# A change to a kernel

A Trainium2 kernel in raw Bass. Each change is traced through the code before it is run; then its result is given, and at the end why.

## The inputs

From the reference program:

~~~python
D_MODEL = 1024
BATCH = 1
SEQ = 1024
DEPTH = 1
DEC_BATCH = 8
DEC_SEQ = 8
PAST_LEN = 1024
PAGE_SIZE = 128
N_BRANCH = 3
BRANCH_W = 512
CONV_W = BRANCH_W
CONV_K = 31
HG_HEADS = 4
HG_DK = 128
HG_DV = 128
HG_CHUNK = 64
ATT_HEADS = 8
ATT_HD = 64
Q_BLOCK = 128
PEER_HEADS = 8
N_KEYS = 128
N_EXPERTS = N_KEYS * N_KEYS
PEER_DK = 256
PEER_TOPK = 16
PEER_BLOCK = 128
FORGET_BIAS_INIT = 3.0
EPS = 1e-6
GATE_FLOOR = 1e-20
MASK_VALUE = -1e30
IN_SIZES = (2 * CONV_W, HG_HEADS * HG_DK, HG_HEADS * HG_DK, HG_HEADS * HG_DV, HG_HEADS * HG_DV,
            ATT_HEADS * ATT_HD, ATT_HEADS * ATT_HD, ATT_HEADS * ATT_HD, ATT_HEADS, N_BRANCH * D_MODEL)
IN_COLS = sum(IN_SIZES)
kernel_name = 'hybrid_conv_hgrn2_fox_peer_step'
~~~

The reference program's inputs, by name, type and shape:

~~~text
x_prompt: float32 [1, 1024, 1024]
x_sample: float32 [8, 8, 1024]
cache_k: float32 [1, 80, 128, 8, 64]
cache_v: float32 [1, 80, 128, 8, 64]
cache_logf: float32 [1, 80, 128, 8]
state_conv: float32 [1, 8, 30, 512]
state_hgrn: float32 [1, 8, 4, 128, 128]
page_table: int32 [8, 8]
norm1_g: float32 [1, 1024]
w_in: float32 [1, 1024, 7688]
conv_dw: float32 [1, 31, 512]
conv_db: float32 [1, 512]
conv_ln_g: float32 [1, 512]
conv_ln_b: float32 [1, 512]
hg_lb_logits: float32 [1, 512]
hg_norm_g: float32 [1, 128]
att_fb: float32 [1, 8]
w_branch: float32 [1, 3, 512, 1024]
w_out: float32 [1, 1024, 1024]
norm2_g: float32 [1, 1024]
peer_wq: float32 [1, 1024, 2048]
peer_keys: float32 [1, 8, 2, 128, 128]
peer_u: float32 [1, 16384, 1024]
peer_v: float32 [1, 16384, 1024]
final_g: float32 [1024]
~~~

## The kernel

This version passes the check below. Parts that the changes do not touch are left out, as marked.

~~~python
from contextlib import ExitStack
import numpy as np
import concourse.bass as bass
from concourse import mybir
F32, I32, U32 = mybir.dt.float32, mybir.dt.int32, mybir.dt.uint32
ALU, ACT, AX = mybir.AluOpType, mybir.ActivationFunctionType, mybir.AxisListType
P = 128
D = 1024
KD = D // P
SEQ, DB, DT = 1024, 8, 8
NS = DB * DT
T = SEQ + NS
NT = 9
# ... lines 14 to 24 left out
def after(n):
    return n + 1
# ... lines 27 to 34 left out
    def __init__(self, nc, ctx, psum=None):
        self.nc, self.ctx, self.psum, self.banks, self.sems, self.start = nc, ctx, psum, 0, [], []
        ctx.callback(self.clear)
    def sb(self, name, shape, dt=F32):
        return self.ctx.enter_context(self.nc.sbuf_tensor(name, shape, dt))
    def bank(self, name, banks=1):
# ... lines 41 to 64 left out
def stage_norm(nc, io, keep):
    with ExitStack() as ctx:
# ... lines 67 to 72 left out
        consts, sumsq, std, recip, scaled, turned, stored = (
# ... lines 74 to 108 left out
        def _(pe):
            pe.wait_ge(consts, after(48))
            for t in range(NT):
                pe.wait_ge(scaled, after(t + 1))
                if t >= 4:
                    pe.wait_ge(stored, after(t - 3))
# ... lines 115 to 117 left out
def stage_hgrn(nc, io, keep):
    with ExitStack() as ctx:
# ... lines 120 to 129 left out
        at = [m.sb(f"h_at{u}", [P, P]) for u in range(2)]
# ... lines 131 to 156 left out
        def _(sp):
            sp.dma_start(reset[:, :], io["c_reset"].partition_broadcast(P)).then_inc(consts, 16)
            sp.dma_start(masks[:, :, :], io["c_levels"]).then_inc(consts, 16)
            sp.dma_start(batch[:, :], io["c_batch"]).then_inc(consts, 16)
            sp.dma_start(lb[:, 0, :], io["hg_lb"]).then_inc(consts, 16)
            sp.dma_start(gain[:, :], io["hg_norm"]).then_inc(consts, 16)
# ... lines 163 to 176 left out
        def _(pe):
            pe.wait_ge(pool_done, after(1))
            with pe.Fori(0, 4) as i:
# ... lines 180 to 198 left out
                def scores(t):
# ... lines 200 to 213 left out
                    pe.transpose(p_turn[0:n, 0:P], ke[:, cols], keep["ident"][:, :]).then_inc(turn, 1)
                scores(0)
                pe.wait_ge(v_ok, after(3 * i + 3))
                for t in range(NT):
                    n = P if t < NT - 1 else NS
                    if t < NT - 1:
# ... lines 220 to 229 left out
                        for c in range(2):
                            pe.wait_ge(st_ok, after(17 * i + 2 * t + c + 1))
                            pe.matmul(p_o[:, c * 64:c * 64 + 64], state[:, (2 * t + c) % 4, :], qe[:, t * P + c * 64:t * P + c * 64 + 64],
                                      start=False, stop=(c == 1), skip_group_check=True).then_inc((s0_used, o_ps)[c], 1)
# ... lines 234 to 253 left out
        def _(act):
            act.wait_ge(consts, after(80))
            with act.Fori(0, 4) as i:
                act.wait_ge(y_ok, after(i))
# ... lines 258 to 273 left out
                for c in range(3):
                    act.wait_ge(v_z, after(3 * i + c + 1))
                    if c < 2:
                        act.activation(v[:, 4 * c:4 * c + 4, :], pz[3 + c][:, :].rearrange("p (a n) -> p a n", a=4), ACT.Copy).then_inc(v_ok, 1)
                    else:
                        act.activation(v[0:NS, 8, :], pz[5][0:NS, 0:P], ACT.Copy).then_inc(v_ok, 1)
# ... lines 280 to 282 left out
                for t in range(NT):
# ... lines 284 to 287 left out
                    act.activation(keT[0:n, t % 2, :], p_turn[0:n, 0:P], ACT.Copy).then_inc(turned, 1)
                    act.wait_ge(o_ps, after(NT * i + t + 1))
                    act.activation(o[:, t * P:t * P + n], p_o[:, 0:n], ACT.Copy).then_inc(o_ok, 1)
# ... lines 291 to 297 left out
        def _(dve):
            lk = Link(dve, link)
            dve.wait_ge(consts, after(80))
# ... lines 301 to 309 left out
            with dve.Fori(0, 4) as i:
                dve.wait_ge(f_ok, after(3 * i + 3))
                dve.tensor_scalar(f[:, :], f[:, :], lb[:, 6, bass.ds(i, 1)], lb[:, 5, bass.ds(i, 1)], ALU.mult, ALU.add).then_inc(tmp_ok, 1)
                dve.wait_ge(tmp_ok, after(2 * i + 1))
                dve.tensor_scalar(lf[:, :], f[:, :], 1e-20, None, ALU.max).then_inc(fm_ok, 1)
                dve.tensor_scalar(k[:, :], f[:, :], -1.0, 1.0, ALU.mult, ALU.add).then_inc(k_ok, 1)
                dve.wait_ge(lf_ok, after(i + 1))
                dve.tensor_tensor_scan(b[:, :], reset[:, :], lf[:, :], 0.0, ALU.mult, ALU.add).then_inc(b_ok, 1)
# ... lines 318 to 342 left out
                def pick(t):
# ... lines 344 to 352 left out
                    dve.tensor_reduce(at[t % 2][0:n, 0:n], picked[0:n, first:, 0:n].rearrange("p l t -> p t l"), AX.X, ALU.add).then_inc(at_ok, 1)
                pick(0)
                for t in range(NT):
                    if t < NT - 1:
                        for c in range(2):
# ... lines 358 to 364 left out
                            dve.scalar_tensor_tensor(state[:, (2 * t + c + 1) % 4, :], state[:, (2 * t + c) % 4, :], decay[:, end:end + 1],
                                                     p_ds[c][:, 0:P], ALU.mult, ALU.add).then_inc(st_ok, 1)
                        pick(t + 1)
                    else:
                        dve.wait_ge(v_ok, after(3 * i + 3))
# ... lines 370 to 389 left out
                last.then_inc(y_ok, 1)
RING = 6
HEADS, TOPK = 8, 16
EXPERTS = HEADS * TOPK
# ... lines 394 to 408 left out
    def wait(self, back=0):
# ... lines 410 to 418 left out
class Plan:
    def __init__(self, g, start, conv, merge, tap, out, query):
        self.g, self.start, self.tap = g, start, tap
        self.tiles = [(j, 3 * g + j, P if 3 * g + j < 8 else NS) for j in range(3)]
# ... lines 423 to 425 left out
        self.units, self.at = [], start
# ... lines 427 to 446 left out
        self.at = max(self.at, self.one("L", 1).slot + 8)
# ... lines 448 to 464 left out
    def add(self, kind, n, step):
# ... lines 466 to 474 left out
        self.tiles = 3 if g < 2 else 2
# ... lines 476 to 500 left out
PLAN0, PLAN1 = Plan(0, START + 20, 10, 8, 20, 5, 4), Plan(1, FOX1.end, 4, 3, 12, 3, 3)
SAMPLE = PLAN1.end + 6
FOX2 = FoxPlan(2, SAMPLE + DB * BATCH + 14, 7, 3)
FOXES, PLANS = (FOX0, FOX1, FOX2), (PLAN0, PLAN1, Plan(2, FOX2.end, 4, 3, 11, 3, 2))
# ... lines 505 to 510 stand in the diff
    first = CHOOSE.get(t, 14)
    return slots_to(max(t - 1, 0)) + first + (at - 14) * (118 - first) // 104
def stage_experts(nc, io, keep):
    with ExitStack() as ctx:
        m = Place(nc, ctx, keep["psum"])
        ident, xT, branch, groups = keep["ident"], keep["xT"], keep["branch"], keep["groups"]
        ring = m.sb("p_ring", [P, RING, 2 * D])
# ... lines 518 to 530 stand in the diff
        tmp = m.sb("t_tmp", [P, 6 * GW])
        th, qT, s_ev = ([tmp[:, (2 * x + u) * GW:(2 * x + u + 1) * GW] for u in range(2)] for x in range(3))
        tails, taps, ln, mean_w = m.sb("c_tails", [P, 4, HALO]), m.sb("c_taps", [P, 4, CONV_K + 1]), m.sb("c_ln", [P, 2, 4]), m.sb("c_mean_w", [P, P])
        acc = [m.bank(f"p_acc{u}", 2) for u in range(2)]
# ... lines 535 to 537 left out
        scratch = [ring[:, :, :].rearrange("p r n -> p (r n)"), groups[0], groups[1]]
# ... lines 539 to 545 left out
        hT, hx = xT, groups[2][0:NS, 16 * 320:16 * 320 + D].rearrange("p (k n) -> p k n", k=KD)
# ... lines 547 to 556 left out
        lfc, c_all = tmp[0:64, 0:W], tmp[0:64, W:2 * W + NS]
        nmax, rsum, rinv = m.sb("g_nmax", [P, 1]), m.sb("g_rsum", [P, 1]), m.sb("g_rinv", [P, 1])
        sps = m.psum[:, 2048:2048 + W + NS]
        po, pt_new = m.psum[:, 3136:3264], m.psum[:, 3264:3392]
# ... lines 561 to 567 stand in the diff
        e1 = kbias = cand[:, :, :, :].rearrange("p a b c -> p (a b c)")[:, 0:T]
        lf = groups[2][:, 5120:5120 + T]
        def fox_parts(plan):
            g, n, keys = plan.g, plan.full, plan.off + plan.full
# ... lines 572 to 577 left out
            cuts = [flat[:, at + sum(sizes[:x]):at + sum(sizes[:x + 1])] for x in range(13)]
# ... lines 579 to 585 left out
        row_loaded = [m.sem(f"p_row_loaded{n}") for n in range(RING)]
        w_loaded = [m.sem(f"t_w_loaded{u}") for u in range(3)]
        (x_loaded, s_loaded, h_loaded, halo_loaded) = (m.sem("p_" + x + "_loaded") for x in "x s h halo".split())
        xnb_loaded = [m.sem(f"p_xnb_loaded{u}") for u in range(2)]
        k_loaded, v_loaded = [m.sem(f"g_k{u}_loaded") for u in range(2)], m.sem("g_v_loaded")
        lf_loaded = [m.sem(f"g_lf_loaded{n}") for n in range(PAGES)]
# ... lines 592 to 600 stand in the diff
        (mean_set, tanh_ok, glu_ok, c_link, tails_ps, tail_ok, mean_ps, cen_ok, sq_ok, var_ps, std_ok, rec_ok, nrm_ok, sw_ok) = (
            m.sem("c_" + x) for x in "mean_set tanh_ok glu_ok c_link tails_ps tail_ok mean_ps cen_ok sq_ok var_ps std_ok rec_ok nrm_ok sw_ok".split())
        (idx_tmp, lf_ok, zeroed, c_ok, cn_ok, bk_ok, bq0, bq_ok, qr_ok, sc_ps, max_ok, exp_ok, ri_ok, diag_ok, ta_ps, tb_ps, ta_ok, tb_ok, tn_ok,
         pv, o_ok) = (
            m.sem("g_" + x) for x in (
                "idx_tmp lf_ok zeroed c_ok cn_ok bk_ok bq0 bq_ok qr_ok sc_ps max_ok exp_ok ri_ok diag_ok ta_ps tb_ps ta_ok tb_ok tn_ok pv o_ok").split())
        fw_loaded = [m.sem(f"f_w{u}_loaded") for u in range(3)]
        (af_loaded, fk_loaded, fvl_loaded, fc_loaded) = (m.sem("f_" + x + "_loaded") for x in "af k v c".split())
        (f_consts, af_z, af_ok, e1_ok, lf_ok2, cs_ok, kbias_ok, lft, lft_ok, cs_stored, f_stored, fq_z, fk_z, fv_z, fq_ok, fk_ok, fv_ok,
         fkt_ps, fkt_ok, fbq_ok, fs_ps, fmax, fexp, fri, fdiag, fta_ps, ftb_ps, fta_ok, ftb_ok, fpv, fo_ok, new_ok, knew_ok) = (
            m.sem("f_" + x) for x in (
                "consts af_z af_ok e1_ok lf_ok cs_ok kbias_ok lft lft_ok cs_stored stored q_z k_z v_z q_ok k_ok v_ok kt_ps kt_ok bq_ok "
                "s_ps max exp ri diag ta_ps tb_ps ta_ok tb_ok pv o_ok new_ok knew_ok").split())
# ... lines 614 to 618 left out
        def chunk_of(plan, unit):
            return FIRST[plan.g] + sum(2 if x.kind == "C" else 1 for x in plan.filled[:unit.z])
# ... lines 621 to 648 left out
        def released(sp, k):
            g = sum(k >= x for x in BASES[1:])
# ... lines 651 to 679 left out
        def fox_stores(g, i):
            return (0, 30, 50)[g] + (7, 5, 2)[g] * i + (2 if g == 0 and i else 0)
        def fox_sp(sp, plan):
# ... lines 683 to 692 left out
            else:
# ... lines 694 to 698 left out
                sp.wait_ge(f_stored, after(16 * fox_stores(g, 0)))
# ... lines 700 to 703 left out
            for i in range(4):
# ... lines 705 to 723 left out
                if g < 2:
                    for hh in range(2):
                        sp.dma_start(io["kT_scratch"][i * P + hh * 64:i * P + hh * 64 + 64, off:end], kf[hh][own[hh], off:end]).then_inc(f_stored, 16)
                    sp.dma_start(io["v_scratch"].rearrange("(t p) c -> p t c", p=P)[:, 3 * g:3 * g + nt, rows(i)],
                                 vf[:, 3 * g:3 * g + nt, :]).then_inc(f_stored, 16)
                for src, name in ((vf[:, 3 * g:3 * g + nt, :], "new_v"), (kt[:, 0:nt, :], "new_k")):
                    sp.dma_start(io[name + "_prompt"].rearrange("a b (t p) h d -> p (a b t) (h d)", p=P)[:, 3 * g:3 * g + nt, rows(i)],
                                 src).then_inc(f_stored, 16)
                if g == 0:
                    for src, name in ((v_new[:, rows(i)], "new_v"), (k_tok_s[:, rows(i)], "new_k")):
                        sp.dma_start(io[name + "_sample"].rearrange("a b t h d -> (a b t) (h d)")[:, rows(i)], src).then_inc(f_stored, 16)
                if g == 0 and i == 0:
                    sp.wait_ge(lft_ok, after(2))
                    with nc.allow_non_contiguous_dma(reason="8 values per token"):
                        sp.dma_start(io["new_logf_prompt"].rearrange("a b (t p) h -> p (a b t) (h)", p=P), lf_tok[:, 0:8, :]).then_inc(f_stored, 16)
                        sp.dma_start(io["new_logf_sample"].rearrange("a b t h -> (a b t) h"), lf_tok[0:NS, 8, :]).then_inc(f_stored, 16)
# ... lines 740 to 805 left out
        def fox_pe(pe, plan):
# ... lines 807 to 809 left out
            def scores(i, n):
# ... lines 811 to 826 left out
                pe.matmul(wide[:, t * P:(t + 1) * P], ident[:, :], causal[:, :], start=False, stop=True,
                          skip_group_check=True).then_inc(fs_ps, 1)
            def turn(i, n, half):
# ... lines 830 to 840 left out
                last.then_inc((fta_ps, ftb_ps)[half], 1)
# ... lines 842 to 877 left out
        def fox_act(act, plan):
# ... lines 879 to 881 left out
            def turned(i, n, half):
# ... lines 883 to 885 left out
                act.wait_ge((fta_ps, ftb_ps)[half], after((u, plan.long_before(i, n))[half] + 1))
                act.wait_ge(fpv, after(max(u - (1 if plan.twice else 0), 0)))
                end = (t + 1) * P
                if half == 0:
                    act.activation(ptf[x][:, 0:min(end, 512)], pb[2][:, 0:min(end, 512)], ACT.Copy).then_inc(fta_ok, 1)
                else:
                    act.activation(ptf[x][:, 512:end], pb[2][:, 0:end - 512], ACT.Copy).then_inc(ftb_ok, 1)
# ... lines 893 to 901 left out
            if g == 0:
# ... lines 903 to 910 left out
                act.activation(e1[:, :], e1[:, :], ACT.Exp, scale=-1.0).then_inc(e1_ok, 1)
                act.wait_ge(e1_ok, after(2))
                act.activation(e1[:, :], e1[:, :], ACT.Ln, bias=1.0).then_inc(e1_ok, 1)
            for i in range(4):
# ... lines 915 to 917 left out
                if g == 0:
                    act.activation(q_new[:, i, :], pb[0][:, GW:GW + NS], ACT.Copy, scale=0.125).then_inc(new_ok, 1)
# ... lines 920 to 925 left out
                act.wait_ge(f_stored, after(16 * fox_stores(g, i)))
                if g == 0:
                    act.activation(v_new[:, rows(i)], pb[2][0:NS, 3 * P:4 * P], ACT.Copy).then_inc(new_ok, 1)
                act.activation(vf[:, 3 * g:3 * g + nt, :], pb[2][:, 0:full].rearrange("p (t c) -> p t c", t=nt), ACT.Copy).then_inc(fv_ok, 1)
                if g == 0 and i == 0:
                    act.wait_ge(lft, after(1))
                    act.activation(lf_tok[:, 0:8, :], banks[0][3].rearrange("p (t h) -> p t h", t=8)[:, :, 0:8], ACT.Copy).then_inc(lft_ok, 1)
                    act.activation(lf_tok[0:NS, 8, :], banks[0][0][0:NS, 0:8], ACT.Copy).then_inc(lft_ok, 1)
# ... lines 934 to 952 left out
        def fox_dve(dve, plan):
# ... lines 954 to 961 left out
            def shares(i, n):
# ... lines 963 to 968 left out
                dve.tensor_scalar(df[x], ident[:, :], frinv[:, x:x + 1], None, ALU.mult).then_inc(fdiag, 1)
# ... lines 970 to 973 left out
            if g == 0:
# ... lines 975 to 985 left out
                dve.tensor_scalar(kbias[:, :], cs[:, :], row_coef[:, 0:1], row_coef[:, 1:2], ALU.mult, ALU.add).then_inc(kbias_ok, 1)
# ... lines 987 to 990 left out
            for i in range(4):
# ... lines 992 to 1002 left out
                dve.wait_ge(f_stored, after(16 * fox_stores(g, i)))
# ... lines 1004 to 1034 left out
        def trunk_sp(sp, plan):
            g = plan.g
            if g == 2:
                for i in range(2):
                    yield plan.start - 2
                    sp.wait_ge(fo_ok, after(32))
                    sp.wait_ge(f_stored, after(16 * 58))
# ... lines 1042 to 1102 left out
        def units_pe(pe, plan):
            g, n = plan.g, plan.width
            for unit in plan.units:
# ... lines 1106 to 1136 left out
                elif unit.kind == "T":
# ... lines 1138 to 1142 left out
                    pe.transpose(gate[0:NS, P:2 * P], glu_s, ident[:, :]).then_inc(tails_ps, 1)
# ... lines 1144 to 1207 left out
        def units_act(act, plan):
            g, n = plan.g, plan.width
            for unit in plan.units:
                if unit.kind in "CM":
# ... lines 1212 to 1218 left out
                    if unit.kind == "M":
                        act.activation(out, banks[g][unit.gate][:, 0:n], ACT.Tanh, scale=0.5).then_inc(th_ok, 1)
                    else:
                        act.activation(out, banks[g][unit.gate][:, 0:n], ACT.Tanh, scale=0.5).then_inc(tanh_ok, 1)
                        act.wait_ge(tanh_ok, after(4 * g + unit.n + 1))
                        act.activation(out, out, ACT.Copy, scale=0.5, bias=0.5).then_inc(th_ok, 1)
                elif unit.kind == "T":
# ... lines 1226 to 1228 left out
                    act.activation(tail_s[:, unit.n * P:(unit.n + 1) * P], banks[g][unit.gate][0:NS, P:2 * P], ACT.Copy).then_inc(tail_ok, 1)
# ... lines 1230 to 1237 left out
        def swish_act(act, plan):
            g = plan.g
            yield plan.one("L", 1).slot + 6
            if g == 0:
                act.wait_ge(consts, after(16 * CONSTS))
            act.wait_ge(nrm_ok, after(g + 1))
            for i in range(4):
                act.activation(branch[g][:, i, :], branch[g][:, i, :], ACT.Silu, scale=ln[:, 0, i:i + 1], bias=ln[:, 1, i:i + 1]).then_inc(sw_ok, 1)
        def rest_act(act, plan):
            g, n = plan.g, plan.width
            def turned(j, t, nj):
                yield plan.norm + 3 * j + 8
                act.wait_ge(xt_ps, after(3 * g + j + 1))
                act.activation(xnT[g][:, :, j * P:j * P + nj], pairs[g][j % 2].rearrange("p (k n) -> p k n", k=KD)[:, :, 0:nj], ACT.Copy).then_inc(xt_ok, 1)
            for j, t, nj in plan.tiles:
# ... lines 1253 to 1260 left out
                act.activation(stat[0:nj, j, 1:2], stat[0:nj, j, 0:1], ACT.Sqrt, scale=1.0 / D, bias=keep["eps"][0:nj, 0:1]).then_inc(sd_ok, 1)
# ... lines 1262 to 1264 left out
            def s_copy(c):
# ... lines 1266 to 1271 left out
                if first:
                    act.activation(s[:, c, :], banks[g][2 + c % 2][:, 0:P], ACT.Copy).then_inc(s_part, 1)
                if plan.full < GW:
                    act.activation(s_ev[c % 2][0:NS, 2 * P:GW], banks[g][2 + c % 2][0:NS, 2 * P:GW], ACT.Copy).then_inc(s_part, 1)
                act.activation(s_ev[c % 2][:, first:plan.full], banks[g][2 + c % 2][:, first:plan.full], ACT.Copy).then_inc(s_ok, 1)
            for c in range(16):
# ... lines 1278 to 1280 left out
                act.activation(qT[c % 2][:, 0:n], banks[g][c % 2][:, 0:n], ACT.Copy).then_inc(q_ok, 1)
# ... lines 1282 to 1284 left out
        def units_dve(dve, ch, plan):
            g, n = plan.g, plan.width
            for unit in plan.of("M"):
# ... lines 1288 to 1294 left out
                if nb == 1:
                    dve.scalar_tensor_tensor(to, gate, 1.0, value, ALU.add, ALU.mult).then_inc(mg_ok, 1)
                else:
# ... lines 1298 to 1300 left out
                    dve.tensor_tensor(to, to, gate, ALU.add).then_inc(mg_ok, 1)
        def conv_ops(g):
            return (0, 132, 264, 524)[g]
        def conv_dve(dve, ch, plan):
            g, n, full = plan.g, plan.width, plan.full
            for i in range(4):
# ... lines 1307 to 1309 left out
                if i == 0 and g:
                    dve.wait_ge(h_stored, after(16 * 3 * g))
                    dve.wait_ge(f_stored, after(16 * (50, 58)[g - 1]))
# ... lines 1313 to 1334 left out
                if g == 0 and i == 0:
                    dve.wait_ge(consts, after(16 * CONSTS))
# ... lines 1337 to 1358 left out
        def rest_dve(dve, plan):
            g, n = plan.g, plan.width
            for cc in range(8):
# ... lines 1362 to 1365 left out
                if plan.full < GW:
                    to = hx[0:NS, cc, :]
                    dve.scalar_tensor_tensor(to, banks[g][cc % 4][0:NS, 2 * P:GW], 0.5, to, ALU.mult, ALU.add).then_inc(res_part, 1)
                to = hT[g][:, cc, 0:plan.full]
                dve.scalar_tensor_tensor(to, banks[g][cc % 4][:, 0:plan.full], 0.5, to, ALU.mult, ALU.add).then_inc(res_ok, 1)
            for j, t, nj in plan.tiles:
                yield plan.norm + 3 * j + 3
                if g == 0 and j == 0:
                    dve.wait_ge(consts, after(16 * CONSTS))
# ... lines 1375 to 1379 left out
        def choose_sp(sp, t, u):
# ... lines 1381 to 1385 left out
            if t >= 2:
                sp.wait_ge(dot_ok, after(slots_to(t - 1)))
            sp.dma_start(xn[:, u, :], io["xn_scratch"][t * P:(t + 1) * P, :]).then_inc(xnb_loaded[u], 16)
            if t:
                yield choose_at(t, 12)
                if t >= 2:
                    sp.wait_ge(acc_ps, after(t - 1))
                for half in range(2):
                    sp.wait_ge(s_stored[half], after(16 * s_stored_by(g, 16)))
                sp.wait_ge(idx_ok, after(t))
# ... lines 1396 to 1409 left out
            ch.wait()
            ch(dve.max_index(ind[:, 8:16], val[:, 8:16], values))
            yield
        def choose_dve(dve, ch, t, u):
# ... lines 1414 to 1419 stand in the diff
                if t == 0:
                    dve.wait_ge(s_part, after(c + 1))
                for n, _ in enumerate(top16(dve, ch, s[:, c, :], sv[:, c, :], si[:, c, :])):
                    yield choose_at(t, 14 + (5 * c + n + 1) * 50 // 80)
# ... lines 1424 to 1426 left out
            ch(dve.tensor_tensor(cand[:, :, :, :], pairs[:, :, 0, :].unsqueeze(3).broadcast_to(shape),
                                 pairs[:, :, 1, :].unsqueeze(2).broadcast_to(shape), ALU.add))
            yield choose_at(t, 66)
            for hd in range(HEADS):
                for n, _ in enumerate(top16(dve, ch, cand[:, hd, :, :].rearrange("p a b -> p (a b)"), top[:, hd, :], pos[:, hd, :])):
                    yield choose_at(t, 66 + (5 * hd + n + 1) * 24 // 40)
            for half in range(2):
                yield choose_at(t, 91 + 8 * half)
                ch.wait()
                if half == 0:
# ... lines 1437 to 1442 left out
                yield choose_at(t, 93 + 8 * half)
# ... lines 1444 to 1446 left out
                yield choose_at(t, 95 + 8 * half)
                of_half = si_f[:, :, :].rearrange("p (h s) k -> p h s k", s=2)[:, :, half, :]
                ch.wait()
                ch(dve.tensor_tensor(cand[:, :, :, :], cand[:, :, :, :], of_half.unsqueeze(2).broadcast_to(shape), ALU.mult))
                yield choose_at(t, 97 + 8 * half)
                ch.wait()
                ch(dve.tensor_reduce(e_f[:, half, :, :], cand[:, :, :, :], AX.X, ALU.add))
            yield choose_at(t, 107)
            ch.wait()
            ch(dve.scalar_tensor_tensor(e_f[:, 0, :, :], e_f[:, 0, :, :], float(P), e_f[:, 1, :, :], ALU.mult, ALU.add))
            ch.wait()
            dve.tensor_copy(idx[:, u, :].rearrange("p (h k) -> p h k", h=HEADS), e_f[:, 0, :, :]).then_inc(idx_ok, 1)
            wv = w[:, u, :].rearrange("p (h k) -> p h k", h=HEADS)
            dve.tensor_tensor(wv, top[:, :, :], top[:, :, 0:1].broadcast_to([P, HEADS, TOPK]), ALU.subtract).then_inc(wd_ok, 1)
            yield choose_at(t, 113)
            dve.wait_ge(we_ok, after(t + 1))
            dve.tensor_reduce(wsum[:, :, :], wv, AX.X, ALU.add).then_inc(w_ok, 1)
            dve.wait_ge(w_ok, after(3 * t + 1))
            dve.reciprocal(wsum[:, :, :], wsum[:, :, :]).then_inc(w_ok, 1)
            dve.wait_ge(w_ok, after(3 * t + 2))
            dve.tensor_tensor(wv, wv, wsum[:, :, :].broadcast_to([P, HEADS, TOPK]), ALU.mult).then_inc(w_ok, 1)
            if t == 8:
                dve.wait_ge(idx_ok, after(t + 1))
                dve.wait_ge(w_ok, after(3 * t + 3))
                for x in (idx, w):
                    dve.tensor_copy(x[NS:P, u, 0:EXPERTS // 2], x[NS:P, u, EXPERTS // 2:EXPERTS]).then_inc(halved, 1)
        def choose_act(act, t, u):
            yield choose_at(t, 110)
            act.wait_ge(wd_ok, after(t + 1))
            act.activation(w[:, u, :], w[:, u, :], ACT.Exp).then_inc(we_ok, 1)
        def finish_sp(sp, t, u, n):
            base = slots_to(t + 1)
# ... lines 1479 to 1486 stand in the diff
            sp.dma_start(y, hbuf[0:n, :]).then_inc(stored, 16)
# ... lines 1488 to 1494 stand in the diff
            act.activation(hbuf[0:n, :], acc[u][0:n, :], ACT.Square, accum_out=stat_f[0:n, 0:1]).then_inc(fss, 1)
            act.wait_ge(fss, after(t + 1))
            act.activation(stat_f[0:n, 1:2], stat_f[0:n, 0:1], ACT.Sqrt, scale=1.0 / D, bias=keep["eps"][0:n, 0:1]).then_inc(fsd, 1)
        def finish_pe(pe, t, u, n):
            yield slots_to(t + 1) + 7
# ... lines 1500 to 1507 stand in the diff
                                     start=False, stop=(k % 4 == 3 and part == P // n - 1), is_transpose=True, skip_group_check=True)
            last.then_inc(acc_ps, 1)
        def finish_dve(dve, t, u, n):
            yield slots_to(t + 1) + 13
            dve.wait_ge(fsd, after(t + 1))
            dve.reciprocal(stat_f[0:n, 1:2], stat_f[0:n, 1:2]).then_inc(frs, 1)
            dve.wait_ge(frs, after(t + 1))
            dve.scalar_tensor_tensor(hbuf[0:n, :], acc[u][0:n, :], stat_f[0:n, 1:2], gain_f[0:n, :], ALU.mult, ALU.mult).then_inc(y_ok, 1)
# ... lines 1516 to 1552 left out
        def sample_pe(pe):
            for b in range(DB):
# ... lines 1555 to 1579 left out
                for half in range(2):
                    yield at + 12 + half
                    pe.wait_ge(diag_ok, after(b + 1))
                    pe.wait_ge(*((tb_ok, after(b)), (ta_ok, after(b + 1)))[half])
# ... lines 1584 to 1588 left out
                    last.then_inc((ta_ps, tb_ps)[half], 1)
# ... lines 1590 to 1605 left out
        def sample_act(act):
            for b in range(DB):
# ... lines 1608 to 1613 left out
                for half in range(2):
                    yield at + 13 + half
                    act.wait_ge((ta_ps, tb_ps)[half], after(b + 1))
                    act.wait_ge(pv, after(b))
                    act.activation(pT[:, 4 * half:4 * half + 4, :], pb[3].rearrange("p (n r) -> p n r", n=4), ACT.Copy).then_inc((ta_ok, tb_ok)[half], 1)
                act.activation(pT[0:NS, 8, :], pt_new[0:NS, :], ACT.Copy).then_inc(tn_ok, 1)
        def sample_dve(dve):
            for b in range(DB):
# ... lines 1622 to 1631 left out
                dve.tensor_scalar(diag, ident[:, :], rinv[:, 0:1], None, ALU.mult).then_inc(diag_ok, 1)
# ... lines 1633 to 1640 left out
        def prepare(dve, b):
# ... lines 1642 to 1652 left out
            dve.tensor_tensor_scan(c_all[:, 0:W], ones[0:64, 0:1].broadcast_to([64, W]), lfc, 0.0, ALU.mult, ALU.add).then_inc(c_ok, 1)
            dve.wait_ge(c_ok, after(b + 1))
            dve.tensor_scalar(c_all[:, W:W + NS], c_new[:, :], c_all[:, W - 1:W], None, ALU.add).then_inc(cn_ok, 1)
# ... lines 1656 to 1661 left out
            dve.tensor_tensor(bias_q, bias_q, sel[:, 0, :], ALU.add).then_inc(bk_ok, 1)
            yield at
            dve.wait_ge(bk_ok, after(b + 1))
            dve.tensor_scalar(c_all, c_all, row_coef[0:64, 0:1], row_coef[0:64, 1:2], ALU.mult, ALU.add).then_inc(bq_ok, 1)
# ... lines 1666 to 1668 left out
        def _(sp):
            first = [Pace(fox_sp(sp, FOX0)), Pace(trunk_sp(sp, PLANS[0]))]
            for dst, src in ((gain2, "norm2_g"), (gain_f, "final_g"), (pages, "page_table")):
                sp.dma_start(dst[:, :], io[src].partition_broadcast(P)).then_inc(consts, 16)
            for dst, src in ((iota, "c_iota16"), (taps, "conv_taps"), (ln, "conv_ln"), (lane, "c_lane"), (sel, "c_sel"), (mask_new, "c_mask")):
                sp.dma_start(dst[:], io[src]).then_inc(consts, 16)
# ... lines 1675 to 1678 left out
            Pace(choose_sp(sp, 0, 0)).to(EXPERTS)
            trunk = [Pace(fox_sp(sp, FOX1)), Pace(trunk_sp(sp, PLANS[1])), Pace(sample_sp(sp)), Pace(fox_sp(sp, FOX2)), Pace(trunk_sp(sp, PLANS[2]))]
            ends = []
            for t, u, n, slots in tiles():
                work = trunk + ends + ([Pace(choose_sp(sp, t + 1, 1 - u))] if t < 8 else [])
                for c in range(slots):
                    for x in work:
                        x.to(slots_to(t) + c)
                ends = [Pace(finish_sp(sp, t, u, n))]
            ends[0].to(slots_to(9) + EXPERTS)
            sp.wait_ge(stored, after(16 * TILES))
            sp.wait_ge(tails_stored, after(16 * (2 + DB)))
            sp.wait_ge(f_stored, after(16 * 58))
        @block.gpsimd
        def _(pool):
# ... lines 1694 to 1699 left out
            for t, u, n, slots in tiles():
                if t < 8:
                    pool.wait_ge(idx_ok, after(t + 1))
                else:
                    pool.wait_ge(halved, after(2))
# ... lines 1705 to 1711 stand in the diff
        @block.tensor
        def _(pe):
            first = [Pace(fox_project(pe, FOX0)), Pace(fox_pe(pe, FOX0)), Pace(units_pe(pe, PLANS[0])), Pace(rest_pe(pe, PLANS[0]))]
            for at in range(START, 0):
# ... lines 1716 to 1718 left out
                     Pace(fox_project(pe, FOX2)), Pace(fox_pe(pe, FOX2)), Pace(units_pe(pe, PLANS[2])), Pace(rest_pe(pe, PLANS[2]))]
            ends = []
            for t, u, n, slots in tiles():
                if t >= 2:
# ... lines 1723 to 1734 stand in the diff
            ends[0].to(slots_to(9) + EXPERTS)
        @block.scalar
        def _(act):
            first = [Pace(fox_act(act, FOX0)), Pace(units_act(act, PLANS[0])), Pace(swish_act(act, PLANS[0])), Pace(rest_act(act, PLANS[0]))]
# ... lines 1739 to 1741 left out
            Pace(choose_act(act, 0, 0)).to(EXPERTS)
# ... lines 1743 to 1745 left out
            for t, u, n, slots in tiles():
                if t < 8:
                    act.wait_ge(w_ok, after(3 * t + 3))
                else:
                    act.wait_ge(halved, after(2))
                work = ends + trunk + ([Pace(choose_act(act, t + 1, 1 - u))] if t < 8 else [])
                for c in range(slots):
                    at = slots_to(t) + c
                    g = at % RING
                    act.wait_ge(dot_ok, after(at + 1))
# ... lines 1756 to 1764 stand in the diff
            ends[0].to(slots_to(9) + EXPERTS)
        @block.vector
        def _(dve):
            ch, t_ch, c_ch, g_ch = Chain(dve, link), Chain(dve, t_link), Chain(dve, c_link), Chain(dve, idx_tmp)
            first = [Pace(fox_dve(dve, FOX0)), Pace(units_dve(dve, t_ch, PLANS[0])), Pace(conv_dve(dve, c_ch, PLANS[0])), Pace(rest_dve(dve, PLANS[0]))]
            for at in range(START, 0):
                for x in first:
# ... lines 1772 to 1777 stand in the diff
            g_ch(dve.tensor_copy(lane_f[:, :], lane[:, :]))
            g_ch.wait()
            g_ch(dve.tensor_scalar(idx_f, pages_f, 8.0, lane_f[:, 1:2], ALU.mult, ALU.add))
            g_ch.wait()
# ... lines 1782 to 1786 left out
            for t, u, n, slots in tiles():
                work = ends + trunk + ([Pace(choose_dve(dve, ch, t + 1, 1 - u))] if t < 8 else [])
                dve.wait_ge(xnb_loaded[u], 16 * (t // 2 + 1))
                for c in range(slots):
                    at = slots_to(t) + c
                    g = at % RING
# ... lines 1793 to 1798 stand in the diff
            ends[0].to(slots_to(9) + EXPERTS)
OUTPUTS = (
    ("y_prompt", (1, SEQ, D)), ("y_sample", (DB, DT, D)),
    ("new_k_prompt", (1, 1, SEQ, 8, 64)), ("new_v_prompt", (1, 1, SEQ, 8, 64)), ("new_logf_prompt", (1, 1, SEQ, 8)),
# ... lines 1803 to 1806 left out
def build(nc, io, stages):
    with ExitStack() as ctx:
        m = Place(nc, ctx)
        for name, width in (("h_scratch", D), ("xn_scratch", D), ("s_scratch", 2 * D), ("v_scratch", 512)):
# ... lines 1811 to 1813 left out
        keep = {"ident": m.sb("ident", [P, P]), "eps": m.sb("eps", [P, 1]),
                "psum": ctx.enter_context(nc.psum_tensor("psum", [P, 8 * 512], F32))}
# ... lines 1816 to 1824 left out
def laid_out(inputs):
    a = {k: np.asarray(v) for k, v in inputs.items()}
    w = a["w_in"][0].reshape(KD, P, -1).transpose(1, 0, 2)
    def tiles(starts, width=P):
        return np.concatenate([w[:, :, s:s + width].reshape(P, KD * width) for s in starts])
    out = {}
    out["x_all"] = np.concatenate([a["x_prompt"][0], a["x_sample"].reshape(NS, D), np.zeros((TP - T, D), np.float32)])
# ... lines 1832 to 1837 left out
    wb = a["w_branch"][0].reshape(3, 4, P, D).transpose(0, 2, 1, 3)
    out["w_merge"] = np.concatenate([
        np.concatenate([wb[n][:, :, P * i:P * (i + 1)], w[:, :, 4616 + D * n + P * i:4616 + D * n + P * (i + 1)]], 1)
# ... lines 1841 to 1894 left out
    io = {k: nc.dram_tensor("in_" + k, v.shape, mybir.dt.from_np(v.dtype), kind="ExternalInput").ap() for k, v in arrays.items()}
    for name, shape in OUTPUTS:
        io[name] = nc.dram_tensor("out_" + name, shape, F32, kind="ExternalOutput").ap()
# ... lines 1898 to 1900 left out
~~~

## The check

Each version is built for the chip and then run in the instruction-level simulator with its race detector on. The run must end, and the outputs must be finite and agree with the reference within bounds. A version can fail by a data race, a semaphore race, a deadlock, NaN or inf, wrong values, a read of memory that it has not written, or a refusal by the build. The simulator fills memory that was never written with NaN and refuses most reads of bytes that still belong to an earlier tile. The race detector takes semaphore waits and drains, with what follows from them, as order. Queue order serves between TensorE's matmuls and transposes, except in the row-tile case below; on another engine it does not order a compute instruction's write after an earlier compute instruction's read, whatever the distance. It also counts as data races, when nothing orders them, two engines on one PSUM bank and 32-partition quadrant, reads included; two matmuls from different row tiles of one tiling mode into one bank and quadrant; and two Pool instructions in which different Q7 cores both read or both write the same 16 partitions, the cores being counted from each operand's start partition. A wait on an engine's compute instruction covers its earlier compute instructions. Most reads of SBUF or PSUM bytes last written under another tensor's name are refused, padding included.

## Change 1, to the kernel above

~~~diff
--- before.py
+++ after.py
@@ -505,6 +505,10 @@
 CHOOSE = {3: PLAN1.end - 253, 6: PLANS[2].end - 637}
 def tiles():
     return [(t, t % 2, P, EXPERTS) for t in range(8)] + [(8, 0, NS, EXPERTS // 2)]
+def by_dve(c):
+    return c >= 28 and c % 2 == 0
+def summed(at, dve):
+    return sum(by_dve(x % EXPERTS) == dve for x in range(at))
 def slots_to(t):
     return min(t * EXPERTS, 8 * EXPERTS + EXPERTS // 2)
 def choose_at(t, at):
@@ -518,13 +522,14 @@
         xn, cand = m.sb("p_xn", [P, 2, D]), m.sb("p_cand", [P, HEADS, TOPK, TOPK])
         hbuf, gain2, gain_f = m.sb("p_h", [P, D]), m.sb("p_gain2", [P, D]), m.sb("p_gain_f", [P, D])
         s = cand[:, :, :, :].rearrange("p a b c -> p (a b c)").rearrange("p (c n) -> p c n", c=16)
-        yT = s[:, 0:KD, :]
+        yT, h_in, v_sum = s[:, 0:KD, :], s[:, KD:2 * KD, :].rearrange("p c n -> p (c n)"), hbuf
         sv, si = m.sb("p_sv", [P, 16, TOPK]), m.sb("p_si", [P, 16, TOPK], U32)
         si_f = m.sb("p_si_f", [P, 16, TOPK])
         top, pos, pos2 = m.sb("p_top", [P, HEADS, TOPK]), m.sb("p_pos", [P, HEADS, TOPK], U32), m.sb("p_pos2", [P, HEADS, TOPK], U32)
         pos_f, e_f = m.sb("p_pos_f", [P, HEADS, TOPK]), m.sb("p_e_f", [P, 2, HEADS, TOPK])
         w, idx = m.sb("p_w", [P, 2, EXPERTS]), m.sb("p_idx", [P, 2, EXPERTS], U32)
         wsum, iota = m.sb("p_wsum", [P, HEADS, 1]), m.sb("p_iota", [P, TOPK])
+        fold = m.sb("p_fold", [P, NS])
         hid, gl, act_w = m.sb("p_hid", [P, RING]), m.sb("p_gl", [P, RING]), m.sb("p_act_w", [P, RING])
         stat, stat_f = m.sb("t_stat", [P, 3, 2]), m.sb("p_stat_f", [P, 2])
         wst = [m.sb(f"t_w{u}", [P, 12 * P]) for u in range(3)]
@@ -561,7 +566,7 @@
         c_new, q_new, k_new, v_new = keep["c_new"], keep["q_new"], keep["k_new"], keep["v_new"]
         own, other = (slice(0, 64), slice(64, P)), (slice(64, P), slice(0, 64))
         heads, causal, fb = m.sb("f_heads", [P, 2, 8]), m.sb("f_causal", [P, P]), m.sb("f_fb", [P, 1])
-        lf_tok = m.sb("f_lf_tok", [P, NT, 8])
+        lf_tok = top[:, :, :].rearrange("p h k -> p (h k)")[:, 0:NT * 8].rearrange("p (t h) -> p t h", h=8)
         fnmax, frsum, frinv = m.sb("f_nmax", [P, 2]), m.sb("f_rsum", [P, 2]), m.sb("f_rinv", [P, 2])
         w_fox, w_af = [groups[1][:, 3072:4096], groups[1][:, 6144:7168], groups[2][:, 2560:3584]], hbuf
         af = cs = xn[:, :, :].rearrange("p u n -> p (u n)")[:, 0:T]
@@ -592,9 +597,9 @@
         h_stored, xn_stored = m.sem("t_h_stored"), [m.sem(f"t_xn_stored{j}") for j in range(3)]
         s_stored = [m.sem(f"t_s_stored{u}") for u in range(2)]
         stored, tails_stored = m.sem("p_stored"), m.sem("c_tails_stored")
-        (consts, halved, row_free, dot_ok, gl_ok, act_ok, v_ok, yT_ok, acc_ps, y_ok, link, idx_ok, wd_ok, we_ok, w_ok, fss, fsd, frs) = (
+        (consts, halved, row_free, part_ok, dot_ok, gl_ok, act_ok, v_ok, yT_ok, acc_ps, y_ok, link, idx_ok, wd_ok, we_ok, w_ok, fss, fsd, frs) = (
             m.sem("p_" + x) for x in (
-                "consts halved row_free dot_ok gl_ok act_ok v_ok yT_ok acc_ps y_ok link idx_ok wd_ok we_ok w_ok fss fsd frs").split())
+                "consts halved row_free part_ok dot_ok gl_ok act_ok v_ok yT_ok acc_ps y_ok link idx_ok wd_ok we_ok w_ok fss fsd frs").split())
         (g_z, v_z, th_ok, mg_ok, o_ps, res_ok, ss_ok, sd_ok, rs_ok, xn_ok, xt_ps, xt_ok, q_ps, q_ok, s_ps, s_part, s_ok, t_link, res_part) = (
             m.sem("t_" + x) for x in (
                 "g_z v_z th_ok mg_ok o_ps res_ok ss_ok sd_ok rs_ok xn_ok xt_ps xt_ok q_ps q_ok s_ps s_part s_ok t_link res_part").split())
@@ -1414,6 +1419,8 @@
             yield choose_at(t, 14)
             if t:
                 dve.wait_ge(s_loaded, 16 * t)
+            else:
+                dve.wait_ge(f_stored, after(16 * fox_stores(1, 0)))
             ch.wait()
             ch(dve.memset(sv[:, :, :], 0.0))
             for c in range(16):
@@ -1479,8 +1486,9 @@
             g = t // 3
             yield base + 1
             sp.wait_ge(h_stored, after(16 * (3 * (g + 1) + (g == 2))))
-            sp.wait_ge(stored, after(16 * t))
-            sp.dma_start(hbuf[0:n, :], io["h_scratch"][t * P:t * P + n, :]).then_inc(h_loaded, 16)
+            if t < 8:
+                sp.wait_ge(idx_ok, after(t + 2))
+            sp.dma_start(h_in[0:n, :], io["h_scratch"][t * P:t * P + n, :]).then_inc(h_loaded, 16)
             yield base + 18
             sp.wait_ge(y_ok, after(t + 1))
             y = io["y_prompt"][0, t * P:(t + 1) * P, :] if t < 8 else io["y_sample"].rearrange("b t d -> (b t) d")
@@ -1488,7 +1496,7 @@
         def finish_act(act, t, u, n):
             base = slots_to(t + 1)
             yield base + 4
-            act.wait_ge(row_free, after(slots_to(t + 1)))
+            act.wait_ge(row_free, after(summed(slots_to(t + 1), False)))
             act.activation(yT[:, :, :], acc[u].rearrange("p (k n) -> p k n", k=KD), ACT.Copy).then_inc(yT_ok, 1)
             yield base + 10
             act.wait_ge(acc_ps, after(t + 1))
@@ -1500,8 +1508,12 @@
             pe.wait_ge(h_loaded, 16 * (t + 1))
             pe.wait_ge(yT_ok, after(t + 1))
             for hf in range(2):
-                pe.matmul(acc[u][0:n, hf * 512:(hf + 1) * 512], ident[0:n, 0:n], hbuf[0:n, hf * 512:(hf + 1) * 512],
+                pe.matmul(acc[u][0:n, hf * 512:(hf + 1) * 512], ident[0:n, 0:n], h_in[0:n, hf * 512:(hf + 1) * 512],
                           start=True, stop=False, skip_group_check=True)
+            pe.wait_ge(part_ok, after(summed(slots_to(t + 1), True)))
+            for hf in range(2):
+                pe.matmul(acc[u][0:n, hf * 512:(hf + 1) * 512], ident[:, :] if n == P else fold[:, :], v_sum[:, hf * 512:(hf + 1) * 512],
+                          start=False, stop=False, skip_group_check=True)
             for k in range(KD):
                 for part in range(P // n):
                     last = pe.matmul(acc[u][0:n, k * P:(k + 1) * P], yT[:, k, part * n:part * n + n], ident[:, :],
@@ -1705,7 +1717,8 @@
                 for c in range(slots):
                     at = slots_to(t) + c
                     if at >= RING:
-                        pool.wait_ge(row_free, after(at - RING + 1))
+                        dve = by_dve((at - RING) % EXPERTS)
+                        pool.wait_ge(part_ok if dve else row_free, after(summed(at - RING + 1, dve)))
                     pool.indirect_dma_start(ring[:, at % RING, :], None, io["peer_uv"],
                                             bass.IndirectOffsetOnAxis(ap=idx[:, u, c:c + 1], axis=0)).then_inc(row_loaded[at % RING], 16)
                     work.to(at)
@@ -1723,12 +1736,13 @@
                     pe.wait_ge(y_ok, after(t - 1))
                 for c in range(slots):
                     at = slots_to(t) + c
-                    pe.wait_ge(v_ok, after(at + 1))
-                    for k in range(KD):
-                        last = pe.matmul(acc[u][:, k * P:(k + 1) * P], ring[:, at % RING, D + k * P:D + (k + 1) * P], ident[:, :],
-                                         start=(c == 0 and k % 4 == 0), stop=(c == slots - 1 and k % 4 == 3), is_transpose=True,
-                                         skip_group_check=True)
-                    last.then_inc(row_free, 1)
+                    if not by_dve(c):
+                        pe.wait_ge(v_ok, after(summed(at + 1, False)))
+                        for k in range(KD):
+                            last = pe.matmul(acc[u][:, k * P:(k + 1) * P], ring[:, at % RING, D + k * P:D + (k + 1) * P], ident[:, :],
+                                             start=(c == 0 and k % 4 == 0), stop=(c == slots - 1 and k % 4 == 3), is_transpose=True,
+                                             skip_group_check=True)
+                        last.then_inc(row_free, 1)
                     for x in ends + trunk:
                         x.to(at)
                 ends = [Pace(finish_pe(pe, t, u, n))]
@@ -1756,9 +1770,10 @@
                     act.activation(gl[:, g:g + 1], hid[:, g:g + 1], ACT.Gelu).then_inc(gl_ok, 1)
                     act.wait_ge(gl_ok, after(at + 1))
                     act.activation(act_w[:, g:g + 1], gl[:, g:g + 1], ACT.Copy, scale=w[:, u, c:c + 1]).then_inc(act_ok, 1)
-                    act.wait_ge(act_ok, after(at + 1))
-                    act.wait_ge(row_loaded[g], 16 * (at // RING + 1))
-                    act.activation(ring[:, g, D:2 * D], ring[:, g, D:2 * D], ACT.Copy, scale=act_w[:, g:g + 1]).then_inc(v_ok, 1)
+                    if not by_dve(c):
+                        act.wait_ge(act_ok, after(at + 1))
+                        act.wait_ge(row_loaded[g], 16 * (at // RING + 1))
+                        act.activation(ring[:, g, D:2 * D], ring[:, g, D:2 * D], ACT.Copy, scale=act_w[:, g:g + 1]).then_inc(v_ok, 1)
                     for x in work:
                         x.to(at)
                 ends = [Pace(finish_act(act, t, u, n))]
@@ -1772,6 +1787,7 @@
                     x.to(at)
             Pace(choose_dve(dve, ch, 0, 0)).to(EXPERTS)
             dve.wait_ge(zeroed, after(1))
+            dve.tensor_tensor(fold[:, :], ident[:, 0:NS], ident[:, NS:P], ALU.add)
             dve.wait_ge(s_stored[0], after(16 * 8))
             dve.wait_ge(s_stored[1], after(16 * 8))
             g_ch(dve.tensor_copy(pages_f, pages[:, :]))
@@ -1793,6 +1809,16 @@
                     dve.wait_ge(row_loaded[g], 16 * (at // RING + 1))
                     dve.tensor_tensor_reduce(out=ring[:, g, 0:D], in0=ring[:, g, 0:D], in1=xn[:, u, :], scale=1.0, scalar=0.0,
                                              op0=ALU.mult, op1=ALU.add, accum_out=hid[:, g:g + 1]).then_inc(dot_ok, 1)
+                    if c and by_dve(c - 1):
+                        b = (at - 1) % RING
+                        dve.wait_ge(act_ok, after(at))
+                        dve.wait_ge(part_ok, after(summed(at - 1, True)))
+                        if summed(at - 1, True) == summed(slots_to(t), True):
+                            dve.wait_ge(stored, after(16 * t))
+                            dve.tensor_scalar(v_sum[:, :], ring[:, b, D:2 * D], act_w[:, b:b + 1], None, ALU.mult).then_inc(part_ok, 1)
+                        else:
+                            dve.scalar_tensor_tensor(v_sum[:, :], ring[:, b, D:2 * D], act_w[:, b:b + 1], v_sum[:, :],
+                                                     ALU.mult, ALU.add).then_inc(part_ok, 1)
                     for x in work:
                         x.to(at)
                 ends = [Pace(finish_dve(dve, t, u, n))]
~~~

### Trace

1. Hunks.
- `by_dve(c)` is true for even c ≥ 28. `summed` counts slots of either kind.
- `h_in` becomes `s[:, 8:16, :]` (upper half of `cand`), `v_sum` is `hbuf`, and `fold` [128, 64] is new.
- `lf_tok` becomes a view of `top`, 72 of 128 columns.
- New semaphore `part_ok`.
- `choose_dve` t=0 waits on `f_stored`.
- `finish_sp` loads h into `h_in`, waits `idx_ok`, and loses `sp.wait_ge(stored, after(16 * t))`.
- `finish_act` has its `row_free` count rescaled.
- `finish_pe` reads `h_in` and adds `v_sum` to `acc[u]` through `ident` or `fold`.
- Pool waits on `part_ok` or `row_free`.
- The PE loop skips DVE slots, and the ACT loop skips only the `v_ok` activation there.
- DVE writes `fold` and accumulates `v_sum`.

2. Counts. A full tile has 50 DVE slots (28, 30, …, 126) and 78 others. Tile 8 (64 slots from 1024) has 18 DVE slots (28..62) and 46 others.
- PE at at=0 waits for `v_ok` count 1. At at=29 the count is `summed(30, False)` = 29, which matches ACT's 28 + 1 increments.
- c=0 and the last slots, 127 and 63, are non-DVE, so `start` and `stop` survive.
- DVE handles slot c−1 at step c, so slot 126 is handled at c=127 and slot 62 at c=63. No slot is lost.
- `finish_pe` t=0 waits `part_ok` 50, and t=8 waits 418. `finish_act` waits `row_free` 78, up to 670. All are reached.
- The first-slot test at at=29 gives `summed(28, True)` = 0 = `summed(0, True)`. At at=31 it gives 1 ≠ 0. At at=157 it gives 50 = 50. The right branch is taken.

3. Ring reuse. Pool at at=34 has slot 28 a DVE slot and waits `part_ok` 1. That DVE instruction comes after the dot of slot 28 on the same engine, so both halves of the row are free. At at=35 Pool waits `row_free` 29, the matmul for slot 29, which follows `v_ok`, `act_ok` and `dot_ok`.
- ACT rewrites `gl[b]` and `act_w[b]` at slot at+6, after `dot_ok` at+7. That dot is later on DVE than the `v_sum` instruction that reads `act_w[:, b]`, and a wait covers earlier instructions.
- DVE rewrites `hid[g]` after `row_loaded`, which follows Pool's wait on `part_ok`, which follows `act_ok`.
- The row read at step at was covered by DVE's `row_loaded` wait at step at−1.

The ring is closed.

4. `v_sum` in `hbuf`. Tile t's first write waits `stored` 16t, the y store of tile t−1. That store follows `y_ok`, `fsd`, `fss` and `acc_ps`, so PE's read of the previous `v_sum` is complete. Successive updates chain through `part_ok`.
- ACT's Square writes `hbuf` after `acc_ps` t+1, hence after PE's reads of `v_sum`. The previous y store is ordered before it through `part_ok` and `acc_ps`, which replaces the removed SP wait.
- Deadlock? SP issues the y store at base+18 and DVE waits for it at slot 29. `finish_dve` at base+13 precedes that on DVE, so no cycle forms among the printed lines.
- `w_af = hbuf` is read in `fox_project`, whose lines are left out. The printed `af`-related work sits under `g == 0`, before slot 0.

5. `h_in` against `cand`. `idx_ok` count t+2 comes from `choose_dve(t+1)`, after its last `tensor_reduce` of `cand`, so the load follows all DVE reads. For t=8, SP already waited for count 9 at t=7.
- The next writer is the `s` load in `choose_sp(t+2)`. Its DMA line is left out. Among the printed waits is `acc_ps` count (t+2)−1 = t+1, which is `finish_pe(t)`, the reader of `h_in`.
- On SP, `work = trunk + ends + choose` puts the h load at base+1 and the `acc_ps` wait at `choose_at(t+2, 12)`, nominally base+12. `CHOOSE` shifts it for tiles 3 and 6. It stays after base+1 as long as `first` exceeds about 3. The plan ends are left out.
- Last tile: `h_in[0:64]` is loaded at 1089 while `finish_pe(7)` read `h_in[0:128]`. `finish_sp(7)` waited `y_ok` 8 at 1024+18, which follows `acc_ps` 8, so the order holds.
- `yT` (columns 0..1023) is disjoint from `h_in`.
- `kbias` covers `cand[:, 0:1088]` and overlaps `h_in` by 64 columns. Its last printed write precedes tile 0, and `choose_dve` overwrites `cand` on every tile, so it cannot be live at base+1.

6. `lf_tok` in `top`. ACT writes it at g=0, i=0, and SP stores it after `lft_ok` 2. The new wait is `fox_stores(1, 0)` = 30. Group 0 issues 7 DMAs × 4 + 2 = 30, in agreement with the constant. Any FOX1 stores are issued on SP after `choose_sp(0)`. The Trainium skill, "DMA: Bandwidth & Descriptors", warns that a shared semaphore can be filled by a later DMA. None can land before the 30 that this wait counts, because SP itself passes the printed `sp.wait_ge(f_stored, after(16 * fox_stores(g, 0)))` in `fox_sp` before it issues any of them. The same value is printed at `act.wait_ge(f_stored, after(16 * fox_stores(g, i)))` for g=1, i=0, and ACT's `vf` write behind it feeds the `v` stores. All accesses use the name `p_top`, and the first `top16` write follows the wait.

7. `fold`. `ident[:, 0:64] + ident[:, 64:128]` gives fold[p, j] = 1 for p=j or p=j+64. Then fold.T @ v_sum adds partitions j and j+64, which is what tile 8 needs once `halved` has given the upper partitions the second half of the experts. Both inputs start at partition 0.
- The write has no increment. PE waits `part_ok` 418, a later DVE instruction, which covers it.
- DVE already reads `ident` in `shares`.

8. PSUM bits. The Trainium skill, "PSUM — Partial Sum Buffer", says a first matmul clears the bank on the quadrants written and sets the bits for its columns. The h matmul sets all 512 columns on partitions 0:n. The `v_sum` matmul (`start=False`, N=512, one bank each) accumulates there, and the fp32 transposes then add.
- For tile 8, the h matmul has K=64 and the `fold` matmul has K=128. Both start at partition 0, so they are not different row tiles of one mode.
- ACT's read into `yT` precedes these writes through `yT_ok`.

9. Space and operands. `fold` adds 256 bytes per partition and `lf_tok` frees 288. One semaphore is added, and the total cannot be formed. The DVE operands are fp32 SBUF tensors on partitions 0..127, with a pointer scalar starting at partition 0. `v_sum` is fully written by the `tensor_scalar` before the first accumulate.

10. Weighing. The counts match on the first, middle and last trips, and no cycle appears. The riskiest new access is the h load into `h_in` inside `cand`. It is closed by `sp.wait_ge(idx_ok, after(t + 2))` before it and `sp.wait_ge(acc_ps, after(t - 1))` after it. The remaining doubt lies in unprinted users of `hbuf`. The version is expected to pass.

Verdict before the run: it passes the check (chance of passing: 72 in 100).

### Result

The version passed the check. It also gave the right result on a Trainium2 chip.

## Why change 1 passed

A near version failed with a data race:

~~~text
PsumBankConflict: PSUM bank conflict (core 0): PE WRITE(psum) and the earlier PE WRITE(psum) both use PSUM bank 0, partitions 0-31, and nothing orders them: the earlier instruction is PE instruction #10732 and engine PE is only synchronized with PE instructions through #10729. PSUM collision: two Tensor Engine matmuls from different row tiles (stationary operands at SBUF partitions 0 and 64, tiling mode 64x64) write the same PSUM bank quadrant (partitions 0-63 and 0-63) without ordering. The PE array runs different row tiles of one tiling mode concurrently; on trn2 this is NRT error 1004 (PSUM_COLLISION) at 4 or more fp32 columns per matmul and silently wrong sums at 1-2 columns.
[cut]
~~~

From that version to this one (the hunks that bear on the fault; 2 others are left out):

~~~diff
--- before.py
+++ after.py
@@ -530,4 +530,5 @@
         w, idx = m.sb("p_w", [P, 2, EXPERTS]), m.sb("p_idx", [P, 2, EXPERTS], U32)
         wsum, iota = m.sb("p_wsum", [P, HEADS, 1]), m.sb("p_iota", [P, TOPK])
+        fold = m.sb("p_fold", [P, NS])
         hid, gl, act_w = m.sb("p_hid", [P, RING]), m.sb("p_gl", [P, RING]), m.sb("p_act_w", [P, RING])
         stat, stat_f = m.sb("t_stat", [P, 3, 2]), m.sb("p_stat_f", [P, 2])
@@ -1510,7 +1513,6 @@
             pe.wait_ge(part_ok, after(summed(slots_to(t + 1), True)))
             for hf in range(2):
-                for half in range(P // n):
-                    pe.matmul(acc[u][0:n, hf * 512:(hf + 1) * 512], ident[half * n:half * n + n, half * n:half * n + n],
-                              v_sum[half * n:half * n + n, hf * 512:(hf + 1) * 512], start=False, stop=False, skip_group_check=True)
+                pe.matmul(acc[u][0:n, hf * 512:(hf + 1) * 512], ident[:, :] if n == P else fold[:, :], v_sum[:, hf * 512:(hf + 1) * 512],
+                          start=False, stop=False, skip_group_check=True)
             for k in range(KD):
                 for part in range(P // n):
@@ -1786,4 +1788,5 @@
             Pace(choose_dve(dve, ch, 0, 0)).to(EXPERTS)
             dve.wait_ge(zeroed, after(1))
+            dve.tensor_tensor(fold[:, :], ident[:, 0:NS], ident[:, NS:P], ALU.add)
             dve.wait_ge(s_stored[0], after(16 * 8))
             dve.wait_ge(s_stored[1], after(16 * 8))
~~~

The weakest place is tile 8 in `finish_pe`. There n = 64 and `v_sum` holds partial sums on both partition halves, which must be added into `acc[u][0:64]`.

The near version looped `for half in range(P // n)` with stationary `ident[half * n:half * n + n, half * n:half * n + n]`. For n = 64 that gives two 64×64 matmuls, with stationary operands at partitions 0 and 64, both writing partitions 0–63 of one bank with no wait between them. The message names exactly this: tiling mode 64x64, partitions 0 and 64, bank 0 (tile 8 has u = 0).

The rule is in the message and in the Trainium skill, "PSUM — Partial Sum Buffer", which agree: different row tiles of one tiling mode must not write one bank and quadrant unordered. Queue order does not cover them.

This version issues one matmul per bank with `fold[:, :]`, K = 128 from partition 0, against all of `v_sum`. `fold` is `ident[:, 0:NS] + ident[:, NS:P]`, so the array itself adds partitions j and j+64. All printed matmuls of `finish_pe` now start at partition 0, including the later `yT[:, k, part * n:part * n + n]` ones, which split columns. The write of `fold` is covered by PE's `part_ok` wait (count 418), which a later DVE instruction meets.

The trace in hindsight. Steps 7 and 8 decided it: `fold` sums the halves, and the K=64 and K=128 matmuls both start at partition 0. Step 10 ranked the `h_in` load riskiest, whereas the near version broke at the tile-8 matmuls.

Steps 4 (`w_af` readers) and 5 (the `s` load, `CHOOSE` slots, last `kbias` use) rested on left-out lines. The run settles these for the check: no race on `hbuf`, `cand` or `top`, and no semaphore race on the `f_stored` wait for 30 stores. It also settles step 9's space and semaphore totals, since the build accepted them. The separate chip run gave the right result.

To carry over. When a change adds matmuls for a tile of fewer than 128 partitions, list each stationary operand's start partition and tile size. Two with the same tiling mode and different starts that write one PSUM bank and quadrant need a wait or an explicit drain between them, or a change such as one full-height matmul in their place.
